# A change to a kernel

A Trainium2 kernel in Tile. Each change is traced through the code before it is run; then its result is given, and at the end why.

## The inputs

From the reference program:

~~~python
D_MODEL = 1024
BATCH = 1
SEQ = 512
DEPTH = 1
BRANCH_WIDTH = D_MODEL
N_BRANCH = 3
EPS = 1e-6
NEG_INF = -1e30
FORCED = 1e4
LRU_WIDTH = BRANCH_WIDTH
LRU_BLOCKS = 8
LRU_BLOCK = LRU_WIDTH // LRU_BLOCKS
CONV_WIDTH = 4
LRU_C = 8.0
NSA_HEADS = 16
NSA_KV_HEADS = 4
NSA_GROUP = NSA_HEADS // NSA_KV_HEADS
NSA_HEAD_DIM = BRANCH_WIDTH // NSA_HEADS
NSA_WIDTH = NSA_HEADS * NSA_HEAD_DIM
CMP_BLOCK = 32
CMP_STRIDE = 16
CMP_HIDDEN = 256
SLC_BLOCK = 64
SLC_TOP_N = 8
SLC_Q_BLOCK = 64
WINDOW = 256
Q_BLOCK = 128
GLA_HEADS = 4
GLA_KEY_WIDTH = D_MODEL // 2
GLA_VALUE_WIDTH = BRANCH_WIDTH
GLA_DK = GLA_KEY_WIDTH // GLA_HEADS
GLA_DV = GLA_VALUE_WIDTH // GLA_HEADS
GLA_GATE_RANK = 16
GLA_TAU = 16.0
GLA_CHUNK = 32
REL_BUCKETS = 32
REL_MAX_EXACT = 16
REL_MAX_DIST = 128
D_FF = -(-8 * D_MODEL // (3 * 256)) * 256
IN_WIDTH = sum(IN_SIZES)
DEPTH_2 = 2
N_MIXERS = 2
SSD_D_INNER = 2 * D_MODEL
SSD_HEAD_DIM = 64
SSD_N_HEADS = SSD_D_INNER // SSD_HEAD_DIM
SSD_N_GROUPS = 4
def setup_inputs(seed=0):
    out = dict(first_inputs(seed))
    for name, value in second_inputs(seed + 1).items():
        if name != "x":
            out[name + "_2"] = value
    return out
def setup_inputs(seed=0):
    import zlib
    import numpy as np
    out = dict(_drawn_inputs(seed))
    spreads = {}
    factors = {'lru_b_gates': 8.0,
     'ssd_conv_b_2': 8.0,
     'ssd_d_2': 8.0,
     'ssd_norm_w_2': 8.0,
     'moe_b_router_group_2': 8.0,
     'moe_b_router_expert_2': 7.078}
    for name, (base, spread) in spreads.items():
        noise = np.random.default_rng([zlib.crc32(name.encode()), seed]).standard_normal(out[name].shape)
        drawn = base * np.exp(spread * noise) if base else spread * noise
        out[name] = jnp.asarray(drawn.astype(out[name].dtype))
    for name, factor in factors.items():
        out[name] = (out[name] * factor).astype(out[name].dtype)
    return out
~~~

## The kernel

This version passes the check below. Parts that the changes do not touch are left out, as marked.

~~~python
import math
from contextlib import ExitStack
import numpy as np
import concourse.bass as bass
import concourse.tile as tile
from concourse import mybir
F = mybir.dt.float32
R = mybir.dt.float32r
BF = mybir.dt.bfloat16
I32 = mybir.dt.int32
AF = mybir.ActivationFunctionType
OP = mybir.AluOpType
# ... lines 13 to 16 left out
D = 1024
# ... lines 18 to 22 left out
class Fill:
    def __init__(self):
        self.q = []
# ... lines 26 to 37 left out
    for _ in range(n):
        next(gen)
        yield
class Scratch:
    def __init__(self, t):
        self.t, self.at = t, 0
    def tile(self, shape, dtype, **kw):
        n = int(np.prod(shape[1:]))
        v = self.t[:shape[0], self.at:self.at + n]
        self.at += n
        return v if len(shape) == 2 else v.rearrange("p (a b) -> p a b", b=shape[-1])
class Cols:
    def __init__(self):
        self.parts, self.at, self.n = [], {}, 0
# ... lines 52 to 55 left out
        self.at[name] = (self.n, a.shape[1])
# ... lines 57 to 60 left out
def make_consts():
# ... lines 62 to 75 left out
    fr = np.float32(500000.0) ** (-np.arange(0, 16, 2, dtype=np.float32) / np.float32(16))
# ... lines 77 to 94 left out
    for i in range(16):
        for t in range(128):
            if cd[i, t] >= 0:
# ... lines 98 to 105 stand in the diff
        self.cst = ctx.enter_context(tc.tile_pool(name="cst", bufs=1))
        self.ps = self.pool(ctx, "ps", space=PSUM)
        cols, c32 = make_consts()
        self.c_at = cols.at
        self.c = self.cst.tile([128, cols.n], F, name="c128")
        nc.sync.dma_start(self.c, a["c128"])
        self.ident = self.cc("ident")
        self.fine = False
        self.half = self.cst.tile([128, 16], F, name="mhalf")
# ... lines 115 to 125 stand in the diff
        return self.c[:, o:o + n]
    def pool(self, st, name, bufs=1, **kw):
        kw.setdefault("reuse_waits", "tile")
        return st.enter_context(self.tc.tile_pool(name=name, bufs=bufs, **kw))
# ... lines 130 to 139 left out
    def row(self, pool, ap, n, name):
        t = pool.tile([128, n], F, name=name)
        self.nc.sync.dma_start(t, bass.AP(tensor=ap.tensor, offset=ap.offset, ap=[[0, 128], [1, n]]))
        return t
    def split(self, raw, hi, lo):
# ... lines 145 to 156 stand in the diff
            nc.sync.dma_start(t[:, :kn, o:o + n],
                              w[r0:r0 + 128 * kn, c0:c0 + n].rearrange("(k p) f -> p k f", p=128))
            o += n
        self.split(t[:, :kn, :o], hi[:, :kn, :o], lo[:, :kn, :o])
        return hi, lo
    def g_fm(self, segs, x, evac, K=8):
        nc = self.nc
        width = sum(n for _, _, n in segs)
        nt = -(-width // 128)
        ps = [None] * nt
        for kc in range(0, K, 4):
            kn = min(4, K - kc)
            hi, lo = self.piece(segs, kc * 128, kn)
            for j in range(nt):
# ... lines 171 to 173 left out
                for k in range(kn):
                    xh, xl = x(kc + k)
                    for i, (w, v) in enumerate(((hi, xh), (hi, xl), (lo, xh))):
# ... lines 177 to 181 left out
    def g_tm(self, segs, x, evac, K=8, wrow=0, tok=lambda v, t: v[:, 128 * t:128 * t + 128]):
# ... lines 183 to 185 left out
        for kc in range(0, K, 4):
            kn = min(4, K - kc)
            hi, lo = self.piece(segs, wrow + kc * 128, kn)
            for t in range(4):
                if kc == 0:
                    ps[t] = self.mm()
                for k in range(kn):
                    xh, xl = x(kc + k)
                    for i, (w, v) in enumerate(((hi, xh), (lo, xh), (hi, xl))):
# ... lines 195 to 199 left out
    def g_out(self, w, x, evac, wrow=0):
        nc = self.nc
        ws = [self.piece([(w, 512 * h, 512)], wrow, 4) for h in range(2)]
        for t in range(4):
            for h in range(2):
                ps = self.mm()
                for k in range(4):
                    xh, xl = x(k)
                    for i, (v, wv) in enumerate(((xh, ws[h][0]), (xh, ws[h][1]), (xl, ws[h][0]))):
                        nc.tensor.matmul(ps, lhsT=v[:, 128 * t:128 * t + 128], rhs=wv[:, k],
                                         start=(k == 0 and i == 0), stop=(k == 3 and i == 2))
# ... lines 211 to 227 stand in the diff
        hi, lo = self.piece2(segs, 0)
        for j in range(-(-width // 128)):
            m = min(128, width - 128 * j)
            ps = self.mm("lin", "lin")
            for k in range(8):
                xh, xl = x(k)
                for i, (w, v) in enumerate(((hi, xh), (hi, xl), (lo, xh))):
# ... lines 235 to 240 left out
    def g_tm2(self, segs, x, evac, tok=lambda v, t: v[:, 128 * t:128 * t + 128]):
        nc = self.nc
        width = sum(n for _, _, n in segs)
        hi, lo = self.piece2(segs, 0)
        for t in range(4):
            ps = self.mm("lin", "lin")
            for k in range(8):
                xh, xl = x(k)
                for i, (w, v) in enumerate(((hi, xh), (lo, xh), (hi, xl))):
# ... lines 250 to 256 left out
        for _ in self.g_fm(*a, **kw):
            pass
    def lin_tm(self, *a, **kw):
        for _ in self.g_tm(*a, **kw):
# ... lines 261 to 264 left out
        self.nc.vector.tensor_scalar(v, ss, scale, eps, op0=OP.mult, op1=OP.add)
# ... lines 266 to 268 left out
    def softplus(self, pool, out, y, n, name):
        nc = self.nc
        t = lambda s: pool.tile([128, n], F, name=name + s)
        ab, z, d, s, s2, p, m = (t(x) for x in ("a", "z", "d", "s", "q", "p", "m"))
        nc.scalar.activation(ab, y, AF.Abs)
        nc.scalar.activation(z, ab, AF.Exp, scale=-1.0)
# ... lines 275 to 306 left out
class Block1:
# ... lines 308 to 320 left out
    def block1_in(self, st, hT):
        nc, a = self.nc, self.a
        with ExitStack() as s2:
            p = self.pool(s2, "in0", bufs=2)
            x = p.tile([128, 4, D], F, name="x0", bufs=1)
            g = p.tile([128, D], F, name="g0", bufs=1)
# ... lines 327 to 331 left out
            for t in range(4):
                j = p.tile([128, D], F, name="j0")
                ss = p.tile([128, 1], F, name="ss0", bufs=4)
                nc.scalar.activation(j, x[:, t], AF.Square, accum_out=ss)
                r = self.rsqrt(p, ss, 1.0 / D, 1e-6, "r0")
                nc.vector.scalar_tensor_tensor(x[:, t], x[:, t], r, g, op0=OP.mult, op1=OP.mult)
                self.transpose_split(x[:, t], hT[0], hT[1], t)
# ... lines 339 to 345 stand in the diff
        sp = p.tile([128, 8], F, name="lamsp")
        self.softplus(p, sp, y, 8, "lamt")
# ... lines 348 to 350 left out
        nc.vector.tensor_scalar(self.m2sp, sp, -2.0, None, op0=OP.mult)
        nc.vector.tensor_scalar(self.m4sp, sp, -4.0, None, op0=OP.mult)
        nc.vector.tensor_scalar(self.hbg, self.v_bg, 0.5, None, op0=OP.mult)
    def lru(self, hT, yd):
        nc, a = self.nc, self.a
        p, q = self.lp, self.lp2
# ... lines 357 to 362 stand in the diff
            nc.gpsimd.memset(xp[:, :3], 0.0)
            nc.scalar.activation(xp[:, 3:], ps, AF.Copy)
            cw = lambda w: self.v_cw[:, w * 8 + n:w * 8 + n + 1]
            xc = q.tile([128, 512], F, name="xc")
            nc.scalar.activation(xc, ps, AF.Identity, bias=self.v_cb[:, n:n + 1], scale=cw(3))
            for w in (2, 1, 0):
                nc.vector.scalar_tensor_tensor(xc, xp[:, w:w + 512], cw(w), xc, op0=OP.mult, op1=OP.add)
            def gates():
                th = []
# ... lines 372 to 378 stand in the diff
                nc.scalar.activation(t, th[0], AF.Tanh, bias=self.m2sp[:, n:n + 1], scale=self.m2sp[:, n:n + 1])
                e = q.tile([128, 512], F, name="e")
                nc.scalar.activation(e, th[0], AF.Exp, bias=self.m4sp[:, n:n + 1], scale=self.m4sp[:, n:n + 1])
                r0 = q.tile([128, 512], F, name="r0", tag="r0")
                nc.vector.tensor_scalar(r0, e, 0.5, 0.5, op0=OP.mult, op1=OP.add)
                nc.vector.scalar_tensor_tensor(e, t, 1.0, r0, op0=OP.subtract, op1=OP.mult)
                nc.vector.scalar_tensor_tensor(w4[:, j], e, 2.0, r0, op0=OP.add, op1=OP.mult)
                nc.vector.scalar_tensor_tensor(a4[:, j], t, 1.0, w4[:, j], op0=OP.add, op1=OP.mult)
                nc.vector.scalar_tensor_tensor(u4[:, j], th[1], 1.0, xc, op0=OP.add, op1=OP.mult)
                nc.gpsimd.tensor_tensor(u4[:, j], u4[:, j], w4[:, j], op=OP.mult)
            later.append(gates)
# ... lines 390 to 397 left out
        def tail(hf, T):
            t4, w4, a4, u4, g4 = T
            nc.scalar.activation(t4, t4, AF.Sqrt, scale=-0.25)
            for j in range(4):
                u = u4[:, j]
                nc.gpsimd.tensor_tensor(u, u, t4[:, j], op=OP.mult)
                h = q.tile([128, 512], F, name="h", tag="r0")
# ... lines 405 to 428 left out
    def nsa_tables(self, st, q):
        nc, a = self.nc, self.a
        p = self.np0 = self.pool(st, "nsa0", side="right")
        self.kcH = p.tile([128, 4, 32], R, name="kcH")
        self.kcL = p.tile([128, 4, 32], R, name="kcL")
        self.vc = p.tile([32, 4, 128], R, name="vc")
# ... lines 435 to 442 left out
        nc.sync.dma_start(t31, bass.AP(tensor=r31.tensor, offset=r31.offset, ap=[[0, 32], [1, 16]]))
        nc.vector.tensor_tensor(tb, tb, t31, op=OP.subtract)
# ... lines 445 to 454 left out
        nc.gpsimd.memset(self.cb[:, :, 0:15], 0.0)
# ... lines 456 to 463 stand in the diff
        self.nsa_bias(0, lambda h: self.ring[h][:, 256:512])
    def cmp_setup(self, st):
# ... lines 466 to 486 left out
            yield from self.g_fm2([(self.a["w_in"][0], 3072 + 256 * ty, 256)], x, ev)
# ... lines 488 to 494 stand in the diff
            ph = self.mm("ph", "lg")
            for j in range(16):
                nc.tensor.matmul(ph[:, 0:155], lhsT=w1[j // 8][:, j % 8, 128 * m:128 * m + 128],
# ... lines 498 to 542 left out
    def nsa_q(self, g, x):
        Q = self.nQ[g] = self.ngp.tile([128, 4, 512], R, name="Q", bufs=2)
        nc = self.nc
        H, L = (slice(0, 64), slice(64, 128))[::1 - 2 * (g % 2)]
        def ev(j, ps):
            for h in range(2):
                s = ps[64 * h:64 * h + 64]
                hi = Q[H, 2 * j + h]
# ... lines 551 to 588 left out
    def nsa_bias(self, g, dst):
# ... lines 590 to 593 left out
    def nsa_cmp(self, g):
        nc, sp = self.nc, self.nsp
        Q = self.nQ[g]
        H = slice(64 * (g % 2), 64 * (g % 2) + 64)
        pc = self.mm("pc", "lg")
# ... lines 599 to 621 left out
    def nsa_a(self, g, b, ty, out):
        nc, sp = self.nc, self.nsp
        Q, (KH, KL) = self.nQ[g], self.nK[g]
        H = slice(64 * (g % 2), 64 * (g % 2) + 64)
# ... lines 626 to 636 left out
        for h in range(4):
            at = h % per * n
# ... lines 639 to 662 left out
    def nsa_pv(self, O, src, V, first, last, n=128):
        nc, tp = self.nc, self.ntp
        pt = self.tp()
        for h in range(4):
            nc.tensor.transpose(pt[:n, 128 * h:128 * h + 128], src(h), self.ident)
        ph = tp.tile([128, 512], R, name="ph")[:n]
        pl = tp.tile([128, 512], R, name="pl")[:n]
# ... lines 670 to 672 left out
    def nsa_c(self, g, b, ty, A, C, yd):
        nc, sp = self.nc, self.nsp
        S = A
        V = self.nV[g]
        if ty == 0:
            self.nO = self.acc("O")
            order = [(kb, kb) for kb in range(b + 1)]
        elif b == 0:
            order = [(0, 0)]
        else:
            order = [(0, b - 1), (1, b)] + ([(2, b - 2)] if b >= 2 else [])
        O = self.nO
        for i, (pos, kb) in enumerate(order):
            self.nsa_pv(O, lambda h: S[h][:, 128 * pos:128 * pos + 128], V[:, kb, ty], ty == 0 and i == 0, False)
            yield
        if ty == 0:
            return
# ... lines 690 to 696 stand in the diff
                          y.rearrange("p (h q) -> p h q", h=4))
        yield
    def nsa(self, x, yd, fills):
        steps = [(g, b, ty) for g in range(4) for b in range(4) for ty in range(2)]
# ... lines 701 to 707 stand in the diff
        for n, (g, b, ty) in enumerate(steps):
            if n % 8 == 0:
# ... lines 710 to 714 left out
            if n < 31:
                if n % 8 == 1 and g < 3:
                    self.nsa_bias(g + 1, lambda h: bias[:, h])
                if n % 8 == 7:
                    fill.flush()
                    for h in range(4):
                        (nc.scalar.copy if h % 2 else nc.gpsimd.tensor_copy)(self.ring[h][:, 256:512], bias[:, h])
                after = self.nsa_a(*steps[n + 1], nxt)
            hp = lambda: self.tc.high_priority(offset=0)
# ... lines 724 to 766 left out
    def gla_head(self, h, yd):
        nc, p, q = self.nc, self.gp2, self.gp3
        qk, v, og = self.gT[h]
        ss = p.tile([128, 4], F, name="gss")
# ... lines 771 to 774 left out
        nc.scalar.activation(la, pg, AF.Abs, bias=self.v_ba[:, h:h + 1])
        nc.scalar.activation(la, la, AF.Exp, scale=-1.0)
        nc.scalar.activation(la, la, AF.Ln, bias=1.0)
# ... lines 778 to 803 left out
        at = self.mm("at", "lg")
# ... lines 805 to 834 left out
        st = None
# ... lines 836 to 866 left out
    def gla(self, x, yd, proj, extra):
        fill = Fill()
        for h in range(4):
# ... lines 870 to 874 left out
            for _ in self.gla_head(h, yd):
# ... lines 876 to 879 left out
    def merge_gates(self, hT, b, p, th, lin, cols):
        nc = self.nc
        for c in range(1024 // cols):
            def ev(j, ps):
                t = p.tile([128, 512], F, name="mth", bufs=8)
                th.append(t)
# ... lines 886 to 888 left out
    def merge_branch(self, b, yd, acc, p, th, mh):
        nc, a = self.nc, self.a
# ... lines 891 to 897 stand in the diff
            def ev(j, ps):
                o = acc[:, 4 * c + j]
                t = th[4 * c + j]
# ... lines 901 to 905 left out
                if b == 2:
                    hi, lo = mh[0][:, 4 * c + j], mh[1][:, 4 * c + j]
                    nc.scalar.activation(hi, o, AF.Copy, scale=0.5)
                    nc.vector.scalar_tensor_tensor(lo, o, 0.5, hi, op0=OP.mult, op1=OP.subtract)
            self.lin_fm([(a["w_branch"][0, b], 512 * c, 512)], lambda k: (yh[:, k], yl[:, k]), ev)
    def norm_add(self, p, o, ss, g, x, name, t):
        nc = self.nc
# ... lines 913 to 920 stand in the diff
            p = self.pool(s2, "out1", bufs=2)
            o = p.tile([128, 4, D], F, name="o1", bufs=1)
            ss = p.tile([128, 8], F, name="o1ss", bufs=1)
            s2_ = p.tile([128, 4], F, name="h2ss", bufs=1)
            g1 = self.row(p, a["norm_g"][0, 1], D, "g1")
            g2 = self.row(p, a["norm_g"][0, 2], D, "g2")
            xs = a["x"][0].rearrange("(t p) f -> p t f", p=128)
            for t in range(4):
                nc.sync.dma_start(x1[:, t], xs[:, t])
            for h in range(2):
                def ev(t, ps):
                    sl = slice(512 * h, 512 * h + 512)
                    nc.scalar.activation(o[:, t, sl], ps, AF.Copy)
# ... lines 934 to 940 stand in the diff
                        nc.vector.scalar_tensor_tensor(o[:, t], x1[:, t], r, g2, op0=OP.mult, op1=OP.mult)
# ... lines 942 to 944 left out
    def ffn(self, hT, x1):
        nc, a = self.nc, self.a
        w1, w2 = a["w_ffn_in"][0], a["w_ffn_out"][0]
# ... lines 948 to 954 stand in the diff
                H = {}
                for c in range(c0, c1):
                    sg = [None] * 2
                    def ev(j, ps):
# ... lines 959 to 962 left out
                        else:
                            t = sg[j - 2]
                            nc.vector.tensor_tensor(t, t, ps, op=OP.mult)
                            hi = p.tile([128, 512], R, name="hh", bufs=14)
                            lo = p.tile([128, 512], R, name="hl", bufs=14)
                            nc.scalar.activation(hi, t, AF.Copy, scale=0.5)
                            nc.vector.scalar_tensor_tensor(lo, t, 0.5, hi, op0=OP.mult, op1=OP.subtract)
                            H[2 * (c - c0) + j - 2] = (hi, lo)
# ... lines 971 to 977 stand in the diff
                        nc.vector.tensor_tensor(w, ps, w, op=OP.add)
# ... lines 979 to 985 stand in the diff
        tc = self.tc
        yd = [tc.dram_tile([8, 128, 512], F, name=f"yd{i}") for i in range(3)]
        with ExitStack() as s1:
            hp = self.pool(s1, "hT")
            hT = [hp.tile([128, 8, 512], R, name=f"hT{i}") for i in range(2)]
            x = lambda k: (hT[0][:, k], hT[1][:, k])
            self.b1_setup(s1)
            th = []
            with ExitStack() as sb, ExitStack() as sr, ExitStack() as sc:
# ... lines 995 to 1008 left out
                with ExitStack() as s2:
# ... lines 1010 to 1012 left out
                    gh = self.pool(s2, "glah", bufs=1)
# ... lines 1014 to 1027 stand in the diff
                        for _ in self.cmp_hidden(1):
                            fill.step(1)
# ... lines 1030 to 1034 left out
                        self.ntp = self.pool(s3, "nsat", bufs=2)
                        self.nsp = self.pool(s3, "nsas", side="right")
# ... lines 1037 to 1048 left out
                    rest = self.gla(x, yd[2], lambda h: self.gla_project(h, x, gh[h % 2]),
                                    self.merge_gates(hT, 0, tp, th, self.g_fm2, 256))
                    rest.flush()
                sb.close()
                self.banks(s1, mm=4)
                with ExitStack() as s2:
                    mp = self.pool(s2, "mrg1")
                    mh = [mp.tile([128, 8, 512], R, name=f"mh{i}") for i in range(2)]
                    with ExitStack() as s3:
                        p = self.pool(s3, "mrg2", bufs=1)
                        acc = p.tile([128, 8, 512], F, name="macc")
                        for b in range(3):
                            if b:
                                th = []
# ... lines 1063 to 1067 left out
                    x1 = self.xres.tile([128, 4, D], F, name="x1")
# ... lines 1069 to 1072 left out
class Block2:
    ALPHA = 4.0 ** 0.25
    def layer_norm(self, p, x, t, sums, g, b, y, j):
# ... lines 1076 to 1079 left out
        ss = p.tile([128, 1], F, name="lnss", bufs=4)
# ... lines 1081 to 1086 left out
    def ssd(self, x):
        nc, a, tc = self.nc, self.a, self.tc
        w = a["ssd_w_in_2"][0]
        with ExitStack() as st:
# ... lines 1091 to 1113 left out
            def ev_dt(j, ps):
# ... lines 1115 to 1128 left out
                pc = self.tp()
# ... lines 1130 to 1174 left out
            def prep(g, c):
# ... lines 1176 to 1179 left out
                src = csd[8 * g:8 * g + 8, cl]
# ... lines 1181 to 1202 left out
            def main(g, c, pre, state, y):
                xsT, BT, CT, Bt = B[g]
                csB, xs, xr, t = pre
                hs = slice(8 * g, 8 * g + 8)
                cl = slice(128 * c, 128 * c + 128)
# ... lines 1208 to 1223 left out
                for e in range(8):
                    nc.tensor.matmul(yd[:, 64 * e:64 * e + 64], lhsT=csB[:, e], rhs=xr[:, 64 * e:64 * e + 64],
# ... lines 1226 to 1233 stand in the diff
                def ev_z(t, ps):
                    z = q.tile([128, 512], F, name="zt", tag="zt", bufs=1)
# ... lines 1236 to 1238 left out
                    ss = q.tile([128, 1], F, name="yss", bufs=4)
                    nc.scalar.activation(z, y[:, t], AF.Square, accum_out=ss)
                    r = self.rsqrt(q, ss, 1.0 / 512.0, 1e-5, "yr")
                    nc.vector.scalar_tensor_tensor(y[:, t], y[:, t], r, nwr, op0=OP.mult, op1=OP.mult)
                yield from self.g_tm([(w, 512 * g, 512)], xx, ev_z)
            def finish(g, y):
                for t in range(4):
                    c = slice(128 * t, 128 * t + 128)
# ... lines 1247 to 1250 left out
                    nc.scalar.activation(yh[:, :, c], v, AF.Copy)
                    nc.vector.tensor_tensor(yl[:, :, c], v, yh[:, :, c], op=OP.subtract)
# ... lines 1253 to 1290 left out
            rows = q.tile([128, 2, D], F, name="lnrows", tag="xsT")
# ... lines 1292 to 1298 left out
class Attn:
# ... lines 1300 to 1325 left out
    def att(self, x):
        nc, a = self.nc, self.a
        w = a["attn_w_qkv_2"][0]
        with ExitStack() as st:
            self.banks(st, lin=2, lg=2)
            xp = self.pool(st, "xT3")
            xT = [xp.tile([128, 8, 512], R, name=f"xT{i}") for i in range(2)]
# ... lines 1333 to 1337 left out
            p = self.pool(st, "att3")
            cos, sin = self.rope_tables(p, p2)
# ... lines 1340 to 1346 stand in the diff
                self.aT[g] = {}
            fill = Fill()
            fill.add(self.att_qk(0, w, xx, cos, sin), self.att_v(0, w, xx))
            fill.flush()
            for g, nxt in ((0, [self.att_qk(2, w, xx, cos, sin), self.att_v(2, w, xx)]),
# ... lines 1352 to 1355 left out
                for k, (i, h) in enumerate(steps):
# ... lines 1357 to 1368 left out
            for k, (i, h) in enumerate(steps):
                if k == 4:
                    S1 = big("S1", "kT")
                Ss.append(self.att_a(1, i, h, ML[1], None if k < 4 else S1[:, k - 4]))
# ... lines 1373 to 1404 left out
            rows = big("lnrows", "qT", (128, 2, D))
# ... lines 1406 to 1446 left out
        for half in range(2):
# ... lines 1448 to 1451 left out
    def att_a(self, g, i, par, ML, S=None):
# ... lines 1453 to 1456 left out
        k0 = 128 * (i - nk + 1)
# ... lines 1458 to 1532 left out
class Moe:
# ... lines 1534 to 1550 left out
        for n, _ in enumerate(units):
# ... lines 1552 to 1572 left out
    def moe_topk(self, p, ts):
# ... lines 1574 to 1594 left out
        m, ix = [], s4("ix")
# ... lines 1596 to 1606 left out
        g0, g1 = self.gate[0][:, ts], self.gate[1][:, ts]
# ... lines 1608 to 1613 left out
        tt(g1, g0, ex, op=OP.mult)
# ... lines 1615 to 1647 left out
    def moe_spill(self, keep, p):
        nc = self.nc
        tt, ts, stt = nc.vector.tensor_tensor, nc.vector.tensor_scalar, nc.vector.scalar_tensor_tensor
        buf, at = p.tile([128, 1024], F, name="spill", tag="OH"), [0]
# ... lines 1652 to 1660 left out
        st = T(32)
        tt(st, end, nb, op=OP.subtract)
# ... lines 1663 to 1669 left out
        ts(key, key, far, None, op0=OP.subtract)
# ... lines 1671 to 1678 left out
        nc.vector.tensor_reduce(et, cmp, axis=AX.X, op=OP.add)
        ts(et, et, 31.0, None, op0=OP.min)
# ... lines 1681 to 1720 stand in the diff
        for w in (wg, wu):
            wv = w.rearrange("o (p k) f -> p (o k) f", k=8)
# ... lines 1723 to 1725 left out
    def expert_up(self, piece, XG):
        nc, q = self.nc, self.mq
        sb = []
        for which in range(2):
            ps = self.mm()
            n = 0
            for h in range(2):
                pc = piece()
                for hl in range(2):
                    for k in range(4):
                        nc.tensor.matmul(ps, lhsT=XG(4 * h + k), rhs=pc[hl][:, k], start=(n == 0), stop=(n == 15))
# ... lines 1737 to 1742 left out
            sb.append(s)
        return sb
    def expert_mid(self, sb):
        nc, q = self.nc, self.mq
        pt = self.tp()
        for n, s in enumerate(sb):
# ... lines 1749 to 1751 left out
        th = q.tile([128, 256], F, name="mth")
        nc.scalar.activation(th, pt[:, 0:256], AF.Tanh, scale=0.5)
        nc.vector.scalar_tensor_tensor(th, th, 1.0, pt[:, 0:256], op0=OP.add, op1=OP.mult)
        nc.vector.scalar_tensor_tensor(th, th, 0.5, pt[:, 256:512], op0=OP.mult, op1=OP.mult)
        H = q.tile([128, 4, 2, 64], R, name="H", bufs=2)
        tv = th.rearrange("p (j s) -> p j s", j=4)
        nc.scalar.activation(H[:, :, 0], tv, AF.Copy)
        nc.vector.tensor_tensor(H[:, :, 1], tv, H[:, :, 0], op=OP.subtract)
        return H
    def expert_down(self, piece, H, Y, half, gate):
        nc, q = self.nc, self.mq
        py = [self.mm("py0"), self.mm("py1")]
        for h in range(2):
            pc = piece()
            for k in range(2):
# ... lines 1767 to 1773 stand in the diff
            nc.scalar.activation(ys, py[n][64:128], AF.Copy, scale=gate)
            nc.vector.scalar_tensor_tensor(Y[64 * half:64 * half + 64, 512 * n:512 * n + 512], py[n][0:64], gate, ys,
                                           op0=OP.mult, op1=OP.add)
    def slots_out(self, rows, Y, tok):
        nc, q = self.nc, self.mq
        yy = self.myy.tile([128, 2, D], R, name="yy")
        sel = q.tile([128, 512], R, name="sel", bufs=3)
        nc.vector.tensor_scalar(sel[rows], self.iota[rows], tok[rows], None, op0=OP.is_equal)
        nc.scalar.activation(yy[rows, 0], Y[rows], AF.Copy)
        nc.vector.tensor_tensor(yy[rows, 1], Y[rows], yy[rows, 0], op=OP.subtract)
        return rows, yy, sel
    def combine(self, x, group, alpha=1.0, done=None):
        nc = self.nc
        for t in range(4):
            for h in range(2):
                s = slice(512 * h, 512 * h + 512)
                ps = self.acc("cmb")
                if done is not None:
                    nc.tensor.matmul(ps, lhsT=self.ident, rhs=x[:, t, s], start=True, stop=False)
                n = 0
                for rows, yy, sel in group:
                    for hl in range(2):
                        nc.tensor.matmul(ps, lhsT=sel[rows, 128 * t:128 * t + 128], rhs=yy[rows, hl, s],
                                         start=(n == 0 and done is None), stop=(n == 2 * len(group) - 1))
# ... lines 1798 to 1807 left out
    def moe_overflow(self, i, x, X2, wg, wu, wd):
        nc, tc, q = self.nc, self.tc, self.mq
        n = nc.values_load(self.etab[0:1, 16:17], min_val=0, max_val=15)
        with tc.For_i(0, n) as j:
            e = nc.sync.value_load(self.etab[0:1, bass.ds(j, 1)], min_val=0, max_val=31)
            W = [q.tile([128, 4, 4, 128], R, name="XG", bufs=2) for _ in range(2)]
            eq = [W[0][:, :, 0, 0:64], W[0][:, :, 0, 64:128]]
            OH = W[0][:, :, 1, 0:64]
            for k in range(2):
                nc.vector.tensor_tensor(eq[k], self.cc("sio")[:, None, :].to_broadcast([128, 4, 64]),
                                        self.rk[k][:, :, None].to_broadcast([128, 4, 64]), op=OP.is_equal)
                nc.vector.tensor_scalar(self.rk[k], self.rk[k], 64.0, None, op0=OP.subtract)
            nc.vector.tensor_tensor(OH, eq[0], eq[1], op=OP.add)
            XG = W[1].rearrange("p e k f -> p (e k) f")[:, 0:8]
            for k in range(8):
                ps = self.acc("xg")
                for hl in range(2):
                    for t in range(4):
                        nc.tensor.matmul(ps[:, 64 * hl:64 * hl + 64], lhsT=X2[t][:, hl, k::8], rhs=OH[:, t],
# ... lines 1827 to 1834 left out
            tg = q.tile([128, 2], F, name="otg")
            self.token_gate(tg[0:64, 0:1], tg[0:64, 1:2], ps[0:64, 0:1], ps[0:64, 1:2], ps[0:64, 2:3])
# ... lines 1837 to 1846 stand in the diff
    def token_gate(self, tok, gate, v, gh, gl):
        nc = self.nc
# ... lines 1849 to 1851 left out
    def gather(self, e, X2):
        nc, q = self.nc, self.mq
        OH = q.tile([128, 4, 256], R, name="OH")
# ... lines 1855 to 1859 left out
        for kk in range(2):
            xg = q.tile([128, 4, 4, 128], R, name="XG", bufs=2)
            XG.append(xg)
            for k in range(4):
                ps = self.acc("xg")
                for hl in range(2):
                    for t in range(4):
                        nc.tensor.matmul(ps[:, 256 * hl:256 * hl + 256], lhsT=X2[t][:, hl, 4 * kk + k::8], rhs=OH[:, t],
# ... lines 1868 to 1874 left out
        for pr in range(2):
# ... lines 1876 to 1880 left out
            for u in range(2):
                r = slice(64 * u, 64 * u + 64)
# ... lines 1883 to 1886 left out
        return XG
    def moe(self, x, i, done=None):
# ... lines 1889 to 1899 stand in the diff
                self.msrc += (v[e][:4] if e < 32 else []) + (v[e - 1][4:] if e else [])
# ... lines 1901 to 1913 left out
            with ExitStack() as s1, ExitStack() as sx:
                xp = self.pool(sx, "mx")
                X2 = [xp.tile([128, 2, D], R, name=f"X{t}") for t in range(4)]
# ... lines 1917 to 1919 left out
                nc.gpsimd.tensor_tensor(self.lt16[:, 0], self.cc("le"), self.ident, op=OP.subtract)
                nc.gpsimd.memset(self.lt16[:, 1], 1.0)
                for t in range(4):
                    nc.scalar.activation(X2[t][:, 0], x[:, t], AF.Copy)
                    (nc.gpsimd, nc.vector)[t % 2].tensor_tensor(X2[t][:, 1], x[:, t], X2[t][:, 0], op=OP.subtract)
                self.moe_slots(r, p)
                self.moe_values(r, p)
                self.mzero = p.tile([128, 1], F, name="mzero")
# ... lines 1928 to 1931 left out
                for e in range(33):
# ... lines 1933 to 1943 left out
                    if e < 32:
                        H = self.expert_mid(sb)
# ... lines 1946 to 1955 left out
                    group.append(self.slots_out(slice(0, 128), Y, self.tok[:, c:c + 1]))
# ... lines 1957 to 1960 left out
                rows = self.myy.tile([128, 2, D], F, name="lnrows", tag="yy")
                for n, v in enumerate((a["ln_g_2"][i, 1], a["ln_b_2"][i, 1])):
                    self.bc_row(rows[:, n], v)
                def norm(t):
                    self.layer_norm(q, x, t, self.msum[:, t], rows[:, 0], rows[:, 1],
                                    q.tile([128, D], F, name="lny", tag="OH"), q.tile([128, D], BF, name="lnj", tag="ys"))
                    if done is not None:
# ... lines 1968 to 1973 stand in the diff
        x = self.x
# ... lines 1975 to 1985 left out
def kernel(**inputs):
# ... lines 1987 to 1991 left out
    for name in _INS + ["c128", "c32"]:
        v = cols.array() if name == "c128" else c32 if name == "c32" else np.ascontiguousarray(inputs[name])
        arrays[f"in_{name}_dram"] = v
        aps[name] = nc.dram_tensor(f"in_{name}_dram", v.shape, mybir.dt.from_np(v.dtype), kind="ExternalInput").ap()
    out = nc.dram_tensor("out_0_dram", (1, S, D), F, kind="ExternalOutput").ap()
# ... lines 1997 to 2000 left out
~~~

## The check

Each version is built for the chip and then run in the instruction-level simulator with its race detector on. The run must end, and the outputs must be finite and agree with the reference within bounds. A version can fail by a data race, a semaphore race, a deadlock, NaN or inf, wrong values, a read of memory that it has not written, or a refusal by the build. The simulator fills memory that was never written with NaN and refuses most reads of bytes that still belong to an earlier tile. Tile gives a tile its slot at its first write; tiles of one tag take their slots in the order in which the code first writes them, while other ready work may be reordered; a deadlock over slots is found when the kernel is built.

## Change 1, to the kernel above

~~~diff
--- before.py
+++ after.py
@@ -98,8 +98,19 @@
                 ohc[b[i, t], i, t] = 1.0
     c32 = np.concatenate([oh, np.broadcast_to(neg, (32, 384)), ohc.reshape(32, -1)], 1)
     return c, np.ascontiguousarray(c32, np.float32)
+class Slot:
+    def __init__(self, base, i):
+        pair = lambda name, n, at: [base.in_slot(f"{k}{name}_{i}", i, [128, n], d, 4 * at) for k, d in (("raw", F), ("lo", R))]
+        self.whole = pair("", 2048, 0)
+        self.half = [pair(n, 1024, 1024 * j) for j, n in enumerate("ab")]
+class Rows:
+    def __init__(self, rows):
+        self.rows = rows
+    def __getitem__(self, ix):
+        p, k, f = ix if len(ix) == 3 else (*ix, slice(None))
+        return self.rows[k][p, f]
 class Base:
-    SLOTS = 5
+    SLOTS = 7
     def __init__(self, ctx, tc, a, out):
         self.ctx, self.tc, self.nc, self.a, self.out = ctx, tc, tc.nc, a, out
         nc = self.nc
@@ -115,11 +126,10 @@
         nc.gpsimd.memset(self.half, -0.5)
         self.ones512 = self.cst.tile([128, 128], F, name="ones")
         nc.vector.memset(self.ones512, 1.0)
-        at = -(-nc.sbuf_base // 32) * 32
-        nc.alloc_sbuf_tensor("wring", [128, self.SLOTS * 2048], F)
-        self.slots = [[nc.alloc_sbuf_tensor_at(f"{n}{i}", [128, 2048], d, offset=at + 8192 * i).ap()
-                       for n, d in (("wraw", F), ("wlo", R))] for i in range(self.SLOTS)]
-        self.nslot = 0
+        self.slot0 = -(-nc.sbuf_base // 32) * 32
+        nc.alloc_sbuf_tensor("slots", [128, self.SLOTS * 2048], F)
+        self.slots = [Slot(self, i) for i in range(self.SLOTS)]
+        self.order, self.at = range(5), 0
         self.wsp = self.pool(ctx, "wsp", bufs=2)
     def cc(self, name):
         o, n = self.c_at[name]
@@ -145,12 +155,14 @@
         nc = self.nc
         nc.scalar.activation(hi, raw, AF.Copy)
         nc.vector.tensor_tensor(lo, raw, hi, op=OP.subtract)
-    def wslot(self, k):
-        self.nslot += 1
-        return [v.rearrange("p (k f) -> p k f", k=k) for v in self.slots[self.nslot % self.SLOTS]]
+    def in_slot(self, name, i, shape, dtype, at=0):
+        return self.nc.alloc_sbuf_tensor_at(name, shape, dtype, offset=self.slot0 + 8192 * i + at).ap()
+    def wslot(self):
+        self.at += 1
+        return self.slots[self.order[self.at % len(self.order)]]
     def piece(self, segs, r0, kn):
         nc = self.nc
-        t, lo = self.wslot(4)
+        t, lo = (v.rearrange("p (k f) -> p k f", k=4) for v in self.wslot().whole)
         hi = self.wsp.tile([128, 4, 512], R, name="whi")
         o = 0
         for w, c0, n in segs:
@@ -211,17 +223,21 @@
                 evac(t, h, ps)
                 yield
     def piece2(self, segs, r0):
-        t, lo = self.wslot(8)
+        nc = self.nc
         hi = self.wsp.tile([128, 8, 256], R, name="whi")
-        o = 0
-        for w, c0, n in segs:
-            self.nc.sync.dma_start(t[:, :, o:o + n], w[r0:r0 + 1024, c0:c0 + n].rearrange("(k p) f -> p k f", p=128))
-            o += n
-        nc = self.nc
-        nc.scalar.activation(hi[:, :, :o], t[:, :, :o], AF.Copy)
-        for e, k in ((nc.vector, slice(0, 5)), (nc.gpsimd, slice(5, 8))):
-            e.tensor_tensor(lo[:, k, :o], t[:, k, :o], hi[:, k, :o], op=OP.subtract)
-        return hi, lo
+        rows = []
+        for j, half in enumerate(self.wslot().half):
+            t, lo = (v.rearrange("p (k f) -> p k f", k=4) for v in half)
+            o = 0
+            for w, c0, n in segs:
+                r = r0 + 512 * j
+                nc.sync.dma_start(t[:, :, o:o + n], w[r:r + 512, c0:c0 + n].rearrange("(k p) f -> p k f", p=128))
+                o += n
+            h = hi[:, 4 * j:4 * j + 4, :o]
+            nc.scalar.activation(h, t[:, :, :o], AF.Copy)
+            (nc.vector, nc.gpsimd)[j].tensor_tensor(lo[:, :, :o], t[:, :, :o], h, op=OP.subtract)
+            rows += [lo[:, k] for k in range(4)]
+        return hi, Rows(rows)
     def g_fm2(self, segs, x, evac):
         nc = self.nc
         width = sum(n for _, _, n in segs)
@@ -339,7 +355,7 @@
     def lru_setup(self, st):
         nc, a = self.nc, self.a
         p = self.lp = self.pool(st, "lru1")
-        self.lru_w = p.tile([128, 16, 128], F, name="lru_w")
+        self.lru_w = self.in_slot("lru_w", 5, [128, 16, 128], F)
         nc.sync.dma_start(self.lru_w, a["lru_w_gates"][0].rearrange("g n c e -> c (g n) e"))
         y = p.tile([128, 8], F, name="lamn")
         nc.vector.tensor_scalar(y, self.v_lam, -1.0, None, op0=OP.mult)
@@ -357,6 +373,7 @@
         w_in = a["w_in"][0]
         x = lambda k: (hT[0][:, k], hT[1][:, k])
         later = []
+        tanhs = self.in_slot("tanhs", 6, [128, 4, 512], F)
         def conv(n, j, T, ps):
             t4, w4, a4, u4, g4 = T
             xp = q.tile([128, 515], F, name="xp")
@@ -372,7 +389,7 @@
                 for g in range(2):
                     pg = self.mm("pg", "lg")
                     nc.tensor.matmul(pg, lhsT=self.lru_w[:, g * 8 + n], rhs=xc, start=True, stop=True)
-                    h = q.tile([128, 512], F, name=f"th{g}")
+                    h = tanhs[:, 2 * (n % 2) + g]
                     nc.scalar.activation(h, pg, AF.Tanh, bias=self.hbg[:, g * 8 + n:g * 8 + n + 1], scale=0.5)
                     th.append(h)
                 t = t4[:, j]
@@ -456,8 +473,9 @@
         nc.gpsimd.memset(self.cb[:, :, 31:56], BIG)
         nc.vector.tensor_tensor(self.cb[:, :, 15:31], ps[:, :256].rearrange("p (c h) -> p h c", h=16),
                                 self.cc("cmask")[:, None, :].to_broadcast([128, 16, 16]), op=OP.add)
-    def nsa_ring(self, p):
-        self.ring = [p.tile([128, 640], F, name=f"ring{i}") for i in range(4)]
+    def nsa_ring(self):
+        r = self.in_slot("nsa_ring", 5, [128, 4, 640], F)
+        self.ring = [r[:, i] for i in range(4)]
         for r in self.ring:
             self.nc.gpsimd.memset(r[:, 0:256], 0.0)
             self.nc.gpsimd.tensor_copy(r[:, 512:640], self.cc("wmask"))
@@ -488,7 +506,7 @@
     def cmp_hidden(self, ty):
         nc, a, q = self.nc, self.a, self.cq
         hid = q.tile([128, 2, 4, 31], F, name=f"hid{ty}")
-        w1 = [self.wslot(8)[0] for _ in range(2)]
+        w1 = [self.wslot().whole[0].rearrange("p (k f) -> p k f", k=8) for _ in range(2)]
         for jh in range(2):
             nc.sync.dma_start(w1[jh], a["cmp_w1"][0, ty, 1024 * jh:1024 * jh + 1024].rearrange("(j p) f -> p j f", p=128))
         for m in range(2):
@@ -690,7 +708,7 @@
         self.nsa_pv(O, lambda h: C[:, b, h], self.vc[:, g], False, True, 32)
         t = sp.tile([64, 512], F, name="yt")
         nc.scalar.activation(t, O[64:128], AF.Copy)
-        y = sp.tile([64, 512], F, name="yb")
+        y = self.ny
         nc.scalar.activation(y, O[0:64], AF.Copy)
         nc.gpsimd.tensor_tensor(y, y, t, op=OP.add)
         nc.sync.dma_start(yd[2 * g:2 * g + 2, :, 128 * b:128 * b + 128].rearrange("f (e d) q -> d (f e) q", d=64),
@@ -701,7 +719,8 @@
         fill = Fill()
         nxt = []
         nc = self.nc
-        bias = self.ntp.tile([128, 4, 256], F, name="bias", bufs=1)
+        bias = self.in_slot("nsa_bias", 5, [128, 4, 256], F, 10240)
+        self.ny = self.in_slot("nsa_y", 5, [64, 512], F, 14336)
         C = self.nsa_cmp(0)
         for _ in self.nsa_a(*steps[0], nxt):
             pass
@@ -891,7 +910,7 @@
         yh = p.tile([128, 8, 512], R, name="yh")
         yl = p.tile([128, 8, 512], R, name="yl")
         for k in range(2):
-            t = self.wslot(4)[0]
+            t = self.wslot().whole[0].rearrange("p (k f) -> p k f", k=4)
             nc.sync.dma_start(t, yd[4 * k:4 * k + 4].rearrange("k p t -> p k t"))
             self.split(t, yh[:, 4 * k:4 * k + 4], yl[:, 4 * k:4 * k + 4])
         for c in range(2):
@@ -913,8 +932,8 @@
         s = p.tile([128, 1], F, name=name + "s", bufs=4)
         nc.vector.tensor_tensor(s, ss[:, 2 * t:2 * t + 1], ss[:, 2 * t + 1:2 * t + 2], op=OP.add)
         r = self.rsqrt(p, s, 1.0 / D, 1e-6, name)
-        nc.vector.scalar_tensor_tensor(o[:, t], o[:, t], r, g, op0=OP.mult, op1=OP.mult)
-        nc.vector.tensor_tensor(x[:, t], x[:, t], o[:, t], op=OP.add)
+        nc.vector.scalar_tensor_tensor(o, o, r, g, op0=OP.mult, op1=OP.mult)
+        nc.vector.tensor_tensor(x[:, t], x[:, t], o, op=OP.add)
     def block1_out(self, mh, x1, hT):
         nc, a = self.nc, self.a
         with ExitStack() as s2:
@@ -934,7 +953,7 @@
                     j = p.tile([128, 512], F, name="j1")
                     nc.scalar.activation(j, ps, AF.Square, accum_out=ss[:, 2 * t + h:2 * t + h + 1])
                     if h == 1:
-                        self.norm_add(p, o, ss, g1, x1, "n1", t)
+                        self.norm_add(p, o[:, t], ss, g1, x1, "n1", t)
                         jj = p.tile([128, D], F, name="jj")
                         nc.scalar.activation(jj, x1[:, t], AF.Square, accum_out=s2_[:, t:t + 1])
                         r = self.rsqrt(p, s2_[:, t:t + 1], 1.0 / D, 1e-6, "n2")
@@ -948,7 +967,7 @@
         x = lambda k: (hT[0][:, k], hT[1][:, k])
         with ExitStack() as s2:
             p = self.pool(s2, "ffn", bufs=2)
-            o = p.tile([128, 4, D], F, name="o2", bufs=1)
+            o = [v[:, t] for v in (self.in_slot(f"o2_{i}", 5 + i, [128, 2, D], F) for i in range(2)) for t in range(2)]
             ss = p.tile([128, 8], F, name="o2ss", bufs=1)
             g3 = self.row(p, a["norm_g"][0, 3], D, "g3")
             for part, (c0, c1) in enumerate(((0, 6), (6, 11))):
@@ -971,7 +990,7 @@
                     self.lin_fm([(w1, 256 * c, 256), (w1, 2816 + 256 * c, 256)], x, ev)
                 for h in range(2):
                     def ev(t, ps):
-                        w = o[:, t, 512 * h:512 * h + 512]
+                        w = o[t][:, 512 * h:512 * h + 512]
                         if part == 0:
                             nc.scalar.activation(w, ps, AF.Copy)
                             return
@@ -979,7 +998,7 @@
                         j = p.tile([128, 512], F, name="j2")
                         nc.scalar.activation(j, w, AF.Square, accum_out=ss[:, 2 * t + h:2 * t + h + 1])
                         if h == 1:
-                            self.norm_add(p, o, ss, g3, x1, "n3", t)
+                            self.norm_add(p, o[t], ss, g3, x1, "n3", t)
                     self.lin_tm([(w2, 512 * h, 512)], lambda k: H[k], ev, K=2 * (c1 - c0), wrow=256 * c0)
     def block1(self, st):
         nc = self.nc
@@ -1014,14 +1033,13 @@
                     with ExitStack() as s3:
                         self.ngp = self.pool(s3, "nsag")
                         self.nQ, self.nK, self.nV = {}, {}, {}
-                        rp = self.pool(s3, "nsar")
                         fill = Fill()
                         fill.add(self.nsa_q(0, x))
                         fill.step(2)
                         for _ in self.cmp_hidden(0):
                             fill.step(1)
                         fill.flush()
-                        self.nsa_ring(rp)
+                        self.nsa_ring()
                         fill.add(self.nsa_q(1, x))
                         fill.step(2)
                         self.cmp_out(0)
@@ -1226,8 +1244,7 @@
                                      start=True, stop=True)
                 nc.vector.tensor_tensor(y[:, c], yd, t, op=OP.add)
                 return sn
-            yh = p.tile([128, 4, 512], R, name="yh")
-            yl = p.tile([128, 4, 512], R, name="yl")
+            yh, yl = (self.in_slot(n, 5 + i, [128, 4, 512], R) for i, n in enumerate(("ssd_yh", "ssd_yl")))
             def zgate(g, y):
                 nwr = q.tile([128, 512], F, name="nwr", bufs=1)
                 self.bc_row(nwr, a["ssd_norm_w_2"][0, 512 * g:512 * g + 512])
@@ -1340,7 +1357,7 @@
             self.aT = {}
             xx = lambda k: (xT[0][:, k], xT[1][:, k])
             big = lambda name, tag, shape=(128, 4, 512), dt=F: self.ap1.tile(list(shape), dt, name=name, tag=tag)
-            u = [p.tile([128, 4, 512], F, name="u0"), None, p.tile([128, 4, 512], F, name="u2")]
+            u = [self.in_slot("u0", 5, [128, 4, 512], F), None, self.in_slot("u2", 6, [128, 4, 512], F)]
             ML = [p.tile([128, 4, 2, 8], F, name=f"ml{g}") for g in range(3)]
             steps = [(i, h) for i in range(4) for h in range(2)]
             for g in (0, 2, 1):
@@ -1681,40 +1698,42 @@
         self.etab = keep.tile([128, 17], I32, name="etab")
         nc.vector.tensor_copy(self.etab[:, 0:16], et)
         nc.vector.tensor_copy(self.etab[:, 16:17], end[:, 31:32])
-    def mload(self, src, t):
-        self.nc.sync.dma_start(t.rearrange("p (k f) -> p k f", k=src.shape[1]), src)
+    def mload(self, src, halves):
+        k = src.shape[1] // 2
+        for j, t in enumerate(halves):
+            self.nc.sync.dma_start(t.rearrange("p (k f) -> p k f", k=k), src[:, k * j:k * j + k])
     def mprefetch(self, n):
         while self.msrc and len(self.mready) < n:
-            c = self.mcount
+            if 7 <= self.mcount < 9:
+                t = self.myy.tile([128, 2, 1024], F, name="mraw", tag="yy")
+                p = [[t[:, j], None] for j in range(2)]
+            else:
+                p = self.wslot().half
             self.mcount += 1
-            lo = None
-            if 6 <= c < 9:
-                t = self.myy.tile([128, 2048], F, name="mraw", tag="yy")
-            elif (c if c < 6 else c - 9) % 6 == 5:
-                t = self.mext.tile([128, 2048], F, name="mraw")
-            else:
-                t, lo = (v[:, 0] for v in self.wslot(1))
-            src = self.msrc.pop(0)
-            self.mload(src, t)
-            self.mready.append((t, lo, src.shape[1]))
+            self.mload(self.msrc.pop(0), [t for t, _ in p])
+            self.mready.append(p)
     def mpiece(self):
         self.mprefetch(1)
-        return self.msplit(*self.mready.pop(0))
-    def msplit(self, t, lo, ne):
-        nc = self.nc
-        hi = (self.wsp, self.mhi)[self.nsplit % 3 == 2].tile([128, 2048], R, name="whi")
+        return self.msplit(self.mready.pop(0))
+    def msplit(self, halves):
+        nc = self.nc
+        hi = (self.wsp, self.mhi)[self.nsplit % 3 == 2].tile([128, 4, 512], R, name="whi")
         self.nsplit += 1
-        if lo is None:
-            lo = self.mlo.tile([128, 2048], R, name="mlo")
-        if self.mzero is None:
-            nc.scalar.activation(hi, t, AF.Copy)
-        else:
-            nc.scalar.activation(hi, t, AF.Identity, bias=self.mzero)
-        c = 1216
-        nc.vector.tensor_tensor(lo[:, :c], t[:, :c], hi[:, :c], op=OP.subtract)
-        nc.gpsimd.tensor_tensor(lo[:, c:], t[:, c:], hi[:, c:], op=OP.subtract)
-        v = lambda z: z.rearrange("p (k f) -> p k f", k=ne)
-        return v(hi), v(lo)
+        rows = []
+        new = None
+        for j, (t, lo) in enumerate(halves):
+            if lo is None:
+                new = new or self.myy.tile([128, 2, 1024], R, name="mlo", tag="yy")
+                lo = new[:, j]
+            h = hi[:, 2 * j:2 * j + 2].rearrange("p k f -> p (k f)")
+            if self.mzero is None:
+                nc.scalar.activation(h, t, AF.Copy)
+            else:
+                nc.scalar.activation(h, t, AF.Identity, bias=self.mzero)
+            self.nhalf += 1
+            (nc.gpsimd if self.nhalf % 2 else nc.vector).tensor_tensor(lo, t, h, op=OP.subtract)
+            rows += [lo[:, 512 * k:512 * k + 512] for k in range(2)]
+        return hi, Rows(rows)
     @staticmethod
     def mviews(wg, wu, wd):
         r = []
@@ -1767,7 +1786,7 @@
                 for hl in range(2):
                     for n in range(2):
                         nc.tensor.matmul(py[n], lhsT=H[:, 2 * h + k].rearrange("p h s -> p (h s)"),
-                                         rhs=pc[hl][:, k, 512 * n:512 * n + 512],
+                                         rhs=pc[hl][:, 2 * k + n],
                                          start=(h == 0 and k == 0 and hl == 0), stop=(h == 1 and k == 1 and hl == 1))
         for n in range(2):
             ys = q.tile([128, 512], F, name="ys")[0:64]
@@ -1837,10 +1856,9 @@
             Y = q.tile([128, D], F, name="oY", tag="OH")
             src = self.mviews(wg[bass.ds(e, 1)], wu[bass.ds(e, 1)], wd[bass.ds(e, 1)])
             def piece():
-                s = src.pop(0)
-                t, lo = (v[:, 0] for v in self.wslot(1))
-                self.mload(s, t)
-                return self.msplit(t, lo, s.shape[1])
+                p = self.wslot().half
+                self.mload(src.pop(0), [t for t, _ in p])
+                return self.msplit(p)
             self.expert_down(piece, self.expert_mid(self.expert_up(piece, lambda k: XG[:, k])), Y, 0, tg[0:64, 1:2])
             for _ in self.combine(x, [self.slots_out(slice(0, 64), Y, tg[:, 0:1])]):
                 pass
@@ -1889,11 +1907,10 @@
         nc, a, tc = self.nc, self.a, self.tc
         wg, wu, wd = a["moe_w_gate_2"][i], a["moe_w_up_2"][i], a["moe_w_down_2"][i]
         with ExitStack() as st:
-            self.mext = self.pool(st, "mext")
-            self.mlo = self.pool(st, "mlo")
+            self.order = range(self.SLOTS)
             self.mhi = self.pool(st, "mhi")
             self.myy = self.pool(st, "myy", bufs=3)
-            self.nsplit = 0
+            self.nsplit = self.nhalf = 0
             self.msrc, self.mready, self.mcount = [], [], 0
             v = [self.mviews(wg[e:e + 1], wu[e:e + 1], wd[e:e + 1]) for e in range(32)]
             for e in range(33):
@@ -1968,6 +1985,7 @@
                         done(t)
                 for _ in self.combine(x, last, 1.0, norm):
                     pass
+            self.order = range(5)
 class Kernel(Base, Block1, Block2, Attn, Moe):
     def run(self):
         self.block1(self.ctx)
~~~

### Trace

1. Hunks in order.
- `Slot`/`Rows`: each 8192 B slot gets aliased views (whole and two 4096 B halves; raw in F, lo in R). `Rows` indexes a list of 2-D views.
- `SLOTS` 5→7, `self.order=range(5)`, `wslot()` without argument, `in_slot`.
- `piece2` works in halves.
- `lru_w`, `tanhs`, `nsa_ring`, `nsa_bias`, `nsa_y`, `o2_0/1`, `ssd_yh/yl`, `u0/u2` move from pools into slots 5 and 6.
- `norm_add` takes a 2-D `o`.
- MoE: `mext` and `mlo` pools go, all 7 slots are used, pieces 7 and 8 are in tag `yy`, splits are by half.

2. Slot construction. `self.slot0` and `self.nc` are set before `Slot(self, i)`. `pair("",2048,0)` covers 8192 B. Halves sit at bytes 4096*j with 1024 elements, so 4096 B each. Names `raw_0, lo_0, rawa_0, loa_0, rawb_0, lob_0` are distinct. The reserved tensor is 7*8192 = 57344 B, and slot 6 ends at exactly that.

3. Sizes in slots 5-6. `lru_w` 16*128*4 = 8192 fills slot 5; `tanhs` 4*512*4 = 8192 fills slot 6. `nsa_ring` 4*640*4 = 10240, bytes 0..10239; `nsa_bias` at 10240 takes 4096 to 14336; `nsa_y` at 14336 takes 2048 to 16384. `o2_i` 2*1024*4 = 8192 each; yh, yl, u0 and u2 8192 each. Nothing inside one phase overlaps and nothing runs past slot 6.

4. Are aliased names ordered against each other? The old ring had `wraw{i}` and `wlo{i}` at one offset: a matmul read `wlo`, and the next `dma_start` wrote `wraw`, with nothing but dependency tracking between them. That only passes under the race detector if overlap is found by address. New overlaps are partial (rawb against raw, `nsa_ring` across two slots). An address-range comparison covers these; only a comparison of equal ranges would not. The printed lines cannot show which, so some risk stays here.

5. Could slots 5-6 be taken by weight pieces while holding data? `order` is `range(5)` from `__init__`; `slots[order[at % 5]]` reaches 0..4 only. `moe` sets `range(self.SLOTS)` at entry and `range(5)` at its end. Inside `moe` no `in_slot` buffer is used. ssd's yh/yl are read before `moe` is entered, and att's u0/u2 are written after the previous `moe`. A dependency by address then orders the first prefetch behind the last yh read.

6. Phase overlap in block 1: is any read of `lru_w` written in code after `nsa_ring`? `gates` reads `lru_w` from `later`, inside `lru`. The call to `lru` is in left-out lines 995-1008, ahead of the `s3` block holding `self.nsa_ring()`. The `sr` stack beside it suggests the same, though its close is unseen. `ffn` comes after all NSA steps, so `o2` has the bytes alone.

7. `tanhs[:, 2*(n%2)+g]`: n=0 uses rows 0,1; n=1 rows 2,3; n=2 rows 0,1 again. `th` is consumed within the same `gates` call (t, e, u4), so in code order row reuse follows its last read. Closed by the `u4[:, j]` line that reads `th[1]` last.

8. `nsa_y`: the next step's `activation(y, ...)` writes while the previous DMA may read. `sp` has one buffer by default, so the old tile was single too; now the write-after-read edge comes from the address. `nsa_c` writes both halves of use (activation, then gpsimd add) before the DMA.

9. `piece2`: j=0 loads rows r0..r0+511 into a [128,4,256] view, j=1 the next 512. `h = hi[:, 4j:4j+4, :o]`, and lo rows are appended as k=0..7. The consumer indexes `[:, k, cols]` (ix length 3) or `[:, k]` (length 2); `Rows` handles both. Vector takes half 0 and GpSimd half 1, SBUF operands only. In-place lo over raw is elementwise at equal addresses.

10. MoE piece layout. Up pieces are [128,4,512]: `k = 2`, half j gets rows 2j, 2j+1 of 512. Rows index = k. Down pieces: two rows of 1024, `k = 1`, half j gets row j; Rows 2j and 2j+1 are its two 512 columns. `rhs=pc[hl][:, 2*k+n]`: k=1,n=0 is row 2, hi flat offset 1024, correct. `hi` is [128,4,512], so `[:, k]` also suits `expert_up`.

11. MoE ring by hand. Pieces 0..6 take seven consecutive slots; 7 and 8 take `yy`; piece 9 takes piece 0's slot, 15 takes piece 6's, 16 takes 9's. A load in code before the earlier piece's split would overwrite it. The old cycle was 6 buffers and needed a steady depth of at most 6; seven is looser. The starting depth 9 is the same total (6+3 against 7+2). The starting call is left out.

12. Can tag `yy` with 3 buffers deadlock? First writes: mraw7 (A), mraw8 (B), mlo7 (C), mlo8. Piece order: 0-3 up(0), 4-7 up(1), 8-9 down(0). mlo8 needs A, whose readers are the two activations and two subtracts of piece 7's split; none waits on mlo8. The first `slots_out` yy follows and needs B or C; B's readers are piece 8's split. C is freed by up(1)'s matmuls, earlier in code. No cycle. `lnrows` joins as before.

13. `nhalf` is set in `moe` before any split. `moe_overflow` passes halves from `wslot().half`, six pieces over seven slots, each consumed before the next wrap.

14. `norm_add`: both callers pass 2-D (`o[:, t]`, `o[t]`); x still takes t. The ffn list gives v0[:,0], v0[:,1], v1[:,0], v1[:,1], matching t=0..3; part 0 writes every half before part 1 adds.

15. Space: +16384 B of slots. Given back: LRU 8192 plus th tiles; NSA 10240+4096+2048 = 16384; ffn 16384; ssd 16384; att 16384; MoE mext+mlo 16384. The merge and `block1_out` phases give nothing back. Merge shows hT 32, mh 32, acc 16, yh/yl 32, mth 16, wsp 16, slots 56: 200 KiB before constants, against about 208 usable. Constants, `xres` and any other live pools are in left-out lines, so the total cannot be formed; this is the real build risk.

16. Weighing: no printed line gives a certain fault. Indices, names, halves and slot lifetimes agree. The riskiest new access is piece 7/8's `mlo` in `yy`, closed by mraw7's last reader preceding mlo8. Residual risks are space in the merge phase (H) and partial alias tracking (B). The forecast is a pass.

Verdict before the run: it passes the check (chance of passing: 73 in 100).

### Result

The version passed the check.

## Why change 1 passed

A near version read memory that it had not written, or went out of bounds:

~~~text
RuntimeError: Attempt to read data for sbuf tensor rawb1536_1_85 (id: 28) accessed memory that's potentially conflicting with
  - raw_1_77 (line 170, 
~~~

From that version to this one (the hunks that bear on the fault; 2 others are left out):

~~~diff
--- before.py
+++ after.py
@@ -103,15 +103,5 @@
         pair = lambda name, n, at: [base.in_slot(f"{k}{name}_{i}", i, [128, n], d, 4 * at) for k, d in (("raw", F), ("lo", R))]
         self.whole = pair("", 2048, 0)
-        self.cut = {c: (pair(f"a{c}", c, 0), pair(f"b{c}", 2048 - c, c)) for c in (1024, 1536)}
-    def rest(self, nc, hi, n, cut):
-        k, f = hi.shape[1:]
-        parts, k0 = [], 0
-        for e, (raw, lo) in zip((nc.vector, nc.gpsimd), self.cut[cut]):
-            raw, lo = (v.rearrange("p (k f) -> p k f", f=f) for v in (raw, lo))
-            k1 = k0 + lo.shape[1]
-            e.tensor_tensor(lo[:, :, :n], raw[:, :, :n], hi[:, k0:k1, :n], op=OP.subtract)
-            parts += [lo[:, i] for i in range(k1 - k0)]
-            k0 = k1
-        return Rows(parts)
+        self.half = [pair(n, 1024, 1024 * j) for j, n in enumerate("ab")]
 class Rows:
     def __init__(self, rows):
@@ -235,13 +224,19 @@
                 yield
     def piece2(self, segs, r0):
-        slot = self.wslot()
-        t = slot.whole[0].rearrange("p (k f) -> p k f", k=8)
+        nc = self.nc
         hi = self.wsp.tile([128, 8, 256], R, name="whi")
-        o = 0
-        for w, c0, n in segs:
-            self.nc.sync.dma_start(t[:, :, o:o + n], w[r0:r0 + 1024, c0:c0 + n].rearrange("(k p) f -> p k f", p=128))
-            o += n
-        self.nc.scalar.activation(hi[:, :, :o], t[:, :, :o], AF.Copy)
-        return hi, slot.rest(self.nc, hi, o, self.CUT)
+        rows = []
+        for j, half in enumerate(self.wslot().half):
+            t, lo = (v.rearrange("p (k f) -> p k f", k=4) for v in half)
+            o = 0
+            for w, c0, n in segs:
+                r = r0 + 512 * j
+                nc.sync.dma_start(t[:, :, o:o + n], w[r:r + 512, c0:c0 + n].rearrange("(k p) f -> p k f", p=128))
+                o += n
+            h = hi[:, 4 * j:4 * j + 4, :o]
+            nc.scalar.activation(h, t[:, :, :o], AF.Copy)
+            (nc.vector, nc.gpsimd)[j].tensor_tensor(lo[:, :, :o], t[:, :, :o], h, op=OP.subtract)
+            rows += [lo[:, k] for k in range(4)]
+        return hi, Rows(rows)
     def g_fm2(self, segs, x, evac):
         nc = self.nc
@@ -1704,35 +1699,40 @@
         nc.vector.tensor_copy(self.etab[:, 0:16], et)
         nc.vector.tensor_copy(self.etab[:, 16:17], end[:, 31:32])
-    def mload(self, src, t):
-        self.nc.sync.dma_start(t.rearrange("p (k f) -> p k f", k=src.shape[1]), src)
+    def mload(self, src, halves):
+        k = src.shape[1] // 2
+        for j, t in enumerate(halves):
+            self.nc.sync.dma_start(t.rearrange("p (k f) -> p k f", k=k), src[:, k * j:k * j + k])
     def mprefetch(self, n):
         while self.msrc and len(self.mready) < n:
             if 7 <= self.mcount < 9:
-                t = self.myy.tile([128, 2048], F, name="mraw", tag="yy")
-                self.mready.append((t, None))
+                t = self.myy.tile([128, 2, 1024], F, name="mraw", tag="yy")
+                p = [[t[:, j], None] for j in range(2)]
             else:
-                slot = self.wslot()
-                t = slot.whole[0]
-                self.mready.append((t, slot))
+                p = self.wslot().half
             self.mcount += 1
-            self.mload(self.msrc.pop(0), t)
+            self.mload(self.msrc.pop(0), [t for t, _ in p])
+            self.mready.append(p)
     def mpiece(self):
         self.mprefetch(1)
-        return self.msplit(*self.mready.pop(0))
-    def msplit(self, t, slot):
+        return self.msplit(self.mready.pop(0))
+    def msplit(self, halves):
         nc = self.nc
         hi = (self.wsp, self.mhi)[self.nsplit % 3 == 2].tile([128, 4, 512], R, name="whi")
         self.nsplit += 1
-        tv = t.rearrange("p (k f) -> p k f", k=4)
-        if self.mzero is None:
-            nc.scalar.activation(hi, tv, AF.Copy)
-        else:
-            nc.scalar.activation(hi, tv, AF.Identity, bias=self.mzero)
-        if slot is not None:
-            return hi, slot.rest(nc, hi, 512, 1536)
-        lo = self.myy.tile([128, 4, 512], R, name="mlo", tag="yy")
-        for e, k in ((nc.vector, slice(0, 2)), (nc.gpsimd, slice(2, 4))):
-            e.tensor_tensor(lo[:, k], tv[:, k], hi[:, k], op=OP.subtract)
-        return hi, lo
+        rows = []
+        new = None
+        for j, (t, lo) in enumerate(halves):
+            if lo is None:
+                new = new or self.myy.tile([128, 2, 1024], R, name="mlo", tag="yy")
+                lo = new[:, j]
+            h = hi[:, 2 * j:2 * j + 2].rearrange("p k f -> p (k f)")
+            if self.mzero is None:
+                nc.scalar.activation(h, t, AF.Copy)
+            else:
+                nc.scalar.activation(h, t, AF.Identity, bias=self.mzero)
+            self.nhalf += 1
+            (nc.gpsimd if self.nhalf % 2 else nc.vector).tensor_tensor(lo, t, h, op=OP.subtract)
+            rows += [lo[:, 512 * k:512 * k + 512] for k in range(2)]
+        return hi, Rows(rows)
     @staticmethod
     def mviews(wg, wu, wd):
@@ -1857,7 +1857,7 @@
             src = self.mviews(wg[bass.ds(e, 1)], wu[bass.ds(e, 1)], wd[bass.ds(e, 1)])
             def piece():
-                slot = self.wslot()
-                self.mload(src.pop(0), slot.whole[0])
-                return self.msplit(slot.whole[0], slot)
+                p = self.wslot().half
+                self.mload(src.pop(0), [t for t, _ in p])
+                return self.msplit(p)
             self.expert_down(piece, self.expert_mid(self.expert_up(piece, lambda k: XG[:, k])), Y, 0, tg[0:64, 1:2])
             for _ in self.combine(x, [self.slots_out(slice(0, 64), Y, tg[:, 0:1])]):
~~~

The easiest place to break was the split of one slot over two engines. `Slot` lays several handles over the same bytes, so `raw_1` and a half of it are different tensors to the simulator.

In the near version the DMA wrote through `slot.whole[0]` (`raw_1`), while `rest` subtracted from `self.cut[cut]`. The refused read is of `rawb1536_1`, which nothing had written under that name, and the message gives `raw_1` as the conflicting owner. The first slot handed out is slot 1, so the read is likely `piece2`'s GpSimd part. The message does not explain why it names the b part and not the a part.

This version keeps one name from write to read. `for j, half in enumerate(self.wslot().half)` takes a raw/lo pair, `dma_start(t[:, :, o:o + n], ...)` fills that raw half, and the activation and the subtract read the same `t`. The matmuls read `lo` through `Rows`, under the name that the subtract wrote. `mload(..., [t for t, _ in p])` with `msplit(p)` does the same, while `piece` and `cmp_hidden` stay on `whole` throughout.

The rule, that bytes are read under the handle that last wrote them, comes from the message and the check's text. The address is the same either way, so the refusal is the simulator's bookkeeping; a chip run of the near version was not run.

The trace in hindsight. Step 9 decided it in substance, since it follows load, `h` and subtract through one half, yet it never states that the write and the read share a handle. Step 4 looked at the aliased names but asked only whether accesses are ordered; the near run shows the danger was a read under a name other than the writer's. The merge sum recounts to 200 KiB and piece 16 does reuse piece 9's slot. The result settles the space doubt of step 15 and, in the simulator, the ordering across overlapping handles of step 4. Steps 5, 6, 11, 12 and 15 rested partly on left-out lines: the phase order, the starting prefetch call and the live pools.

To carry over. When a change lays several fixed-address SBUF handles over one buffer, follow each read back to its last writer and check that both use the same handle, because this simulator refuses most reads through an overlapping one.
